# A change to a kernel

A Trainium2 kernel in Tile. Each change is traced through the code before it is run; then its result is given, and at the end why.

## The inputs

From the reference program:

~~~python
D_MODEL = 1024
BATCH = 1
SEQ = 256
DEPTH = 1
CHUNK = 64
N_HEADS_A = 4
HEAD_DIM_A = 64
WIDTH_A = N_HEADS_A * 2 * HEAD_DIM_A
Q_BLOCK = 128
N_HEADS_B = 8
HEAD_DIM_B = 64
WIDTH_B = N_HEADS_B * HEAD_DIM_B
N_PREV_CHUNKS = 8
REL_CLIP = 128
IN_COLS = 3 * WIDTH_A + 3 * WIDTH_B + 2 * D_MODEL
N_EXPERTS = 32
TOP_K = 4
D_FF = 1024
SWIGLU_ALPHA = 1.702
SWIGLU_LIMIT = 7.0
EXPERT_BLOCK = 128
DEEPNORM_ALPHA = (2 * DEPTH) ** 0.25
DEEPNORM_BETA = (8 * DEPTH) ** -0.25
LN_EPS = 1e-5
kernel_name = "hybrid_diffattn_chunkband_moe_deepnorm"
_drawn_inputs = setup_inputs
def setup_inputs(seed: int = 0) -> dict:
    key = jax.random.key(seed)
    ks = jax.random.split(key, 24)
    L, D, E, F = DEPTH, D_MODEL, N_EXPERTS, D_FF
    nrm = lambda k, shape: jax.random.normal(k, shape, jnp.float32)
    col_scale = np.ones((IN_COLS,), np.float32)
    col_scale[2 * WIDTH_A:3 * WIDTH_A] = DEEPNORM_BETA
    col_scale[3 * WIDTH_A + 2 * WIDTH_B:3 * WIDTH_A + 3 * WIDTH_B] = DEEPNORM_BETA
    return {
        "x": nrm(ks[0], (BATCH, SEQ, D)),
        "ln_in_g": 1.0 + 0.05 * nrm(ks[1], (D,)),
        "ln_in_b": 0.02 * nrm(ks[2], (D,)),
        "w_in": nrm(ks[3], (L, D, IN_COLS)) * (D ** -0.5) * jnp.asarray(col_scale),
        "b_gate": 0.02 * nrm(ks[4], (L, 2 * D)),
        "lambda_q1": 0.1 * nrm(ks[5], (L, HEAD_DIM_A)),
        "lambda_k1": 0.1 * nrm(ks[6], (L, HEAD_DIM_A)),
        "lambda_q2": 0.1 * nrm(ks[7], (L, HEAD_DIM_A)),
        "lambda_k2": 0.1 * nrm(ks[8], (L, HEAD_DIM_A)),
        "subln_w": 1.0 + 0.05 * nrm(ks[9], (L, 2 * HEAD_DIM_A)),
        "rel_bias": 0.1 * nrm(ks[10], (L, N_HEADS_B, 2 * REL_CLIP + 1)),
        "w_branch_a": nrm(ks[11], (L, WIDTH_A, D)) * (WIDTH_A ** -0.5) * DEEPNORM_BETA,
        "w_branch_b": nrm(ks[12], (L, WIDTH_B, D)) * (WIDTH_B ** -0.5) * DEEPNORM_BETA,
        "w_out": nrm(ks[13], (L, D, D)) * (D ** -0.5) * DEEPNORM_BETA,
        "ln1_g": 1.0 + 0.05 * nrm(ks[14], (L, D)),
        "ln1_b": 0.02 * nrm(ks[15], (L, D)),
        "w_router": nrm(ks[16], (L, D, E)) * (D ** -0.5),
        "b_router": 0.01 * nrm(ks[17], (L, E)),
        "w_exp_in": nrm(ks[18], (L, E, D, 2 * F)) * (D ** -0.5) * DEEPNORM_BETA,
        "b_exp_in": 0.01 * nrm(ks[19], (L, E, 2 * F)),
        "w_exp_out": nrm(ks[20], (L, E, F, D)) * (F ** -0.5) * DEEPNORM_BETA,
        "b_exp_out": 0.01 * nrm(ks[21], (L, E, D)),
        "ln2_g": 1.0 + 0.05 * nrm(ks[22], (L, D)),
        "ln2_b": 0.02 * nrm(ks[23], (L, D)),
    }
def setup_inputs(seed=0):
    import zlib
    import numpy as np
    out = dict(_drawn_inputs(seed))
    spreads = {}
    factors = {'b_gate': 8.0,
     'lambda_q1': 200.0,
     'lambda_k1': 4.376,
     'lambda_q2': 5.276,
     'lambda_k2': 7.898,
     'subln_w': 5.985,
     'rel_bias': 8.0,
     'w_branch_b': 3.266,
     'b_router': 21.388,
     'b_exp_in': 26.34,
     'b_exp_out': 8.0,
     'ln2_b': 2.913}
    for name, (base, spread) in spreads.items():
        noise = np.random.default_rng([zlib.crc32(name.encode()), seed]).standard_normal(out[name].shape)
        drawn = base * np.exp(spread * noise) if base else spread * noise
        out[name] = __import__('jax').numpy.asarray(drawn.astype(out[name].dtype))
    for name, factor in factors.items():
        out[name] = (out[name] * factor).astype(out[name].dtype)
    return out
~~~

## The kernel

This version passes the check below. Parts that the changes do not touch are left out, as marked.

~~~python
import math
from contextlib import ExitStack
import concourse.bass as bass
import concourse.tile as tile
from concourse import mybir
from concourse.masks import make_identity
from concourse._compat import with_exitstack
F32 = mybir.dt.float32
F32R = mybir.dt.float32r
BF16 = mybir.dt.bfloat16
I32 = mybir.dt.int32
AF = mybir.ActivationFunctionType
ALU = mybir.AluOpType
AX = mybir.AxisListType
ET = mybir.EngineType
PSUM = bass.MemoryType.PSUM
DRAM = bass.MemoryType.DRAM
P = 128
D = 1024
S = 256
NT = S // P
KC = D // P
HA = 4
HB = 8
DH = 64
NE = 32
FF = 1024
CAP = 64
REL = 128
LN_EPS = 1e-5
ALPHA = 2.0 ** 0.25
LAM_INIT = 0.8 - 0.6 * math.exp(-0.3 * 0)
SW_ALPHA = 1.702
SW_LIMIT = 7.0
NEG = -1e30
# ... lines 36 to 43 left out
):
    nc = tc.nc
    V, A, G, T = nc.vector, nc.scalar, nc.gpsimd, nc.tensor
    const = ctx.enter_context(tc.tile_pool(name="const", bufs=1))
    ring_a = ctx.enter_context(tc.tile_pool(name="ring_a", bufs=5))
    dram = ctx.enter_context(tc.tile_pool(name="dram", bufs=1, space=DRAM))
    es_late, es_heads, es_early = ExitStack(), ExitStack(), ExitStack()
    keep = ctx.enter_context(tc.tile_pool(name="keep", bufs=1))
    late = es_late.enter_context(tc.tile_pool(name="late", bufs=1, side="right"))
    heads = es_heads.enter_context(tc.tile_pool(name="heads", bufs=1, side="right"))
    early = es_early.enter_context(tc.tile_pool(name="early", bufs=1, side="right"))
    ps = ctx.enter_context(tc.tile_pool(name="ps", bufs=1, space=PSUM))
    n_bank = dict.fromkeys(("sc", "po", "mm", "tr"), 0)
    def bank(shape, name, tag):
        n_bank[tag] += 1
        return ps.tile(shape, F32, name=name, tag=f"{tag}{n_bank[tag] % 2}")
    def wslot(pool, name):
        return pool.tile([P, 4096], F32, name=name, tag="w")
    n_turn = [0]
    def turn_by_turn(shape, name):
        n_turn[0] += 1
        return keep.tile(shape, F32, name=name, tag=f"f{n_turn[0] % 4}")
    def row_on_all(v, n=D):
        return bass.AP(tensor=v.tensor, offset=v.offset, ap=[[0, P], [1, n]])
    w_in_v = w_in[0].rearrange("(k p) c -> p k c", p=P)
    def load_w_in(c, parts=1):
        w = wslot(ring_a, f"win{c}").rearrange("p (k c) -> p k c", k=KC)
        n = KC // parts
        for k in range(0, KC, n):
            nc.sync.dma_start(w[:, k:k + n, :], w_in_v[:, k:k + n, c * 512:(c + 1) * 512])
        return w
    def evac(i, dst, src):
        if i % 2:
            A.copy(dst, src)
            return None
        return V.tensor_copy(dst, src)
    pows = []
    def rsqrt_eps(pool, var, shape, name):
        ve = pool.tile(shape, F32, name=f"{name}_ve", tag="rs_ve", bufs=2)
        V.tensor_scalar(ve, var, LN_EPS, None, op0=ALU.add)
        r = pool.tile(shape, F32, name=f"{name}_r", tag="rs_r", bufs=2)
        pows.append(G.tensor_tensor(r, ve, nhalf[:, :shape[1]], op=ALU.pow))
        return r
    def ln_stats(halves, name, done=0):
        st = const.tile([P, 2, 6], F32, name=f"{name}_st", tag="ln_st", bufs=2)
        for j in range(2):
            V.bn_stats(st[:, j, :], halves[j])
        mv = const.tile([P, 2], F32, name=f"{name}_mv", tag="ln_mv", bufs=2)
        V.bn_aggr(mv, st)
        return mv[:, 0:1], rsqrt_eps(const, mv[:, 1:2], [P, 1], name)
    def ln_apply(halves, mu, r, g, b, dst):
        for j in range(2):
            c = slice(j * 512, (j + 1) * 512)
            V.scalar_tensor_tensor(dst[:, c], halves[j], mu, g[j], op0=ALU.subtract, op1=ALU.mult)
        for j in range(2):
            c = slice(j * 512, (j + 1) * 512)
            last = V.scalar_tensor_tensor(dst[:, c], dst[:, c], r, b[j], op0=ALU.mult, op1=ALU.add)
        return last
    def two(ap):
        return [ap[:, j * 512:(j + 1) * 512] for j in range(2)]
    def split(hi, lo, src):
        A.copy(hi, src)
        return V.tensor_tensor(lo, src, hi, op=ALU.subtract)
    W_TAGS = (late, ("w_hi", 4), ("w_lo", 4))
    A_TAGS = (heads, ("oaT0", 1), ("oaT1", 1))
    B_TAGS = (heads, ("obT0", 1), ("obT1", 1))
    F_TAGS = (keep, ("f0", 1), ("f1", 1))
    def split_w(src, name, tags=W_TAGS, eng=V):
        got = []
        n = src.shape[1]
        step = n // 2 if tags is W_TAGS else n
        for k in range(0, n, step):
            part = src[:, k:k + step, :]
            hi, lo = [tags[0].tile(list(part.shape), F32R, name=f"{name}_{k}_{i}", tag=t, bufs=bufs)
                      for i, (t, bufs) in enumerate(tags[1:])]
            A.copy(hi, part)
            (eng[k // step % len(eng)] if isinstance(eng, tuple) else eng).tensor_tensor(lo, part, hi, op=ALU.subtract)
            got += [(hi[:, i, :], lo[:, i, :]) for i in range(step)]
        return got
    def mm3(dst, a, b, first, last):
        T.matmul(dst, a[0], b[0], start=first, stop=False)
        T.matmul(dst, a[0], b[1], start=False, stop=False)
        return T.matmul(dst, a[1], b[0], start=False, stop=last)
    ident = const.tile([P, P], F32, name="ident")
    nhalf = const.tile([P, 8], F32, name="nhalf")
    ones_row = const.tile([1, P], F32, name="ones_row")
    hr = [[keep.tile([P, 512], F32, name=f"hr{t}{j}", tag=f"t{2 * t + j}") for j in range(2)] for t in range(NT)]
    va = early.tile([P, NT, 512], F32, name="va")
    def stay_warm(n, tag="tr1"):
        pw = ps.tile([P, P], F32, name="warm", tag=tag)
        for _ in range(n):
            T.matmul(pw, ident, ident, start=True, stop=True)
# ... lines 136 to 138 left out
    gb_in = early.tile([4, 512], F32, name="gb_in", tag="obs")
# ... lines 140 to 144 left out
    rb = early.tile([HB, 2 * REL + 1], F32, name="rb")
    bg_row = early.tile([16, P], F32, name="bg_row")
    subw = early.tile([P, 1], F32, name="subw")
    lamv = early.tile([1, 4, DH], F32, name="lamv")
    wr = early.tile([P, KC, NE], F32, name="wr")
    br = early.tile([1, NE], F32, name="br")
    gb1 = early.tile([2 * KC, P], F32, name="gb1")
    be_f = early.tile([P, 512], F32, name="be_f", tag="be_f")
# ... lines 153 to 159 left out
    gb2 = const.tile([16, P], F32, name="gb2")
# ... lines 161 to 169 left out
    A.activation(ones_row, ones_row, AF.Exp, scale=0.0)
    stay_warm(8)
    sel = late.tile([4, 4, P], F32R, name="sel", tag="hT_lo")
    V.tensor_copy(sel, ident[0:4, 0:4, None].to_broadcast([4, 4, P]))
    gbs = [late.tile([4, 512], F32R, name=f"gbs{i}", tag=f"mg{i}") for i in range(2)]
# ... lines 175 to 181 left out
    hT = (const.tile([P, KC, S], F32R, name="hT_hi", tag="h1"), late.tile([P, KC, S], F32R, name="hT_lo", tag="hT_lo"))
    stats = [ln_stats(two(xt[0]), "ln0_0")]
    def centre(t, j):
        c = slice(j * 512, (j + 1) * 512)
        V.scalar_tensor_tensor(hr[t][j], xt[t][:, c], stats[t][0], gb[0][j], op0=ALU.subtract, op1=ALU.mult)
    def finish(t, j):
        V.scalar_tensor_tensor(hr[t][j], hr[t][j], stats[t][1], gb[1][j], op0=ALU.mult, op1=ALU.add)
    def turn(t, kk):
        pt = bank([P, 4, P], f"ht{t}_{kk}", "tr")
        for j in range(4):
            T.transpose(pt[:, j, :], hr[t][kk][:, j * P:(j + 1) * P], ident)
        hi, lo_ = [h[:, kk * 4:kk * 4 + 4, t * P:(t + 1) * P] for h in hT]
        A.copy(hi, pt)
        return lambda: V.tensor_tensor(lo_, pt, hi, op=ALU.subtract)
    pm_va = [bank([P, 512], f"pR2_{t}", "mm") for t in range(NT)]
    ws = {}
    def rows_part(t, k2):
        for a, b in ((0, 0), (1, 0), (0, 1)):
            for k in range(k2, k2 + 2):
                T.matmul(pm_va[t], hT[a][:, k, t * P:(t + 1) * P], ws[k2][k % 2][b],
                         start=(k == 0 and a == 0 and b == 0), stop=(k == KC - 1 and b == 1))
    def split_va(k2, tags, eng):
        ws[k2] = split_w(w_va[:, k2:k2 + 2, :], f"w2_{k2}", tags, eng)
# ... lines 205 to 228 left out
    qa = early.tile([P, HA, S], F32, name="qa")
    ka = early.tile([P, HA, S], F32, name="ka")
    def first_split(u):
        w, c = ((w_qa, 0), (w_ka, 1))[u // 4]
        return split_w(w[:, :, u % 4 * P:(u % 4 + 1) * P], f"w{c}_{u % 4}", (A_TAGS, B_TAGS, W_TAGS, W_TAGS)[u % 4])
    def first_mm(u, ws):
        if u % 2 == 0:
            pm_first.append(bank([P, 2, S], f"pT{u // 4}_{u}", "mm"))
        for k in range(KC):
            mm3(pm_first[-1][:, u % 2, :], ws[k], [h[:, k, :] for h in hT], k == 0, k == KC - 1)
        if u % 2:
            evac(u // 2, (qa, ka)[u // 4][:, u % 4 - 1:u % 4 + 1, :], pm_first[-1])
# ... lines 241 to 250 left out
    bg = const.tile([P, 16], F32, name="bg")
    sub08 = const.tile([P, 1], F32, name="sub08")
    nlam = const.tile([P, 1], F32, name="nlam")
    g1p = early.tile([P, 2 * KC], F32, name="g1p")
    wrg = const.tile([P, KC, NE], F32, name="wrg")
    rows = const.tile([P, 2, NE], F32, name="rows")
    ext = early.tile([HB, 384], F32, name="ext")
# ... lines 258 to 260 left out
    lp = early.tile([1, 2, DH], F32, name="lp")
    V.tensor_tensor(lp, lamv[:, 0::2, :], lamv[:, 1::2, :], op=ALU.mult)
    ls = early.tile([1, 2], F32, name="ls")
    V.tensor_reduce(ls, lp, axis=AX.X, op=ALU.add)
    le = early.tile([1, 2], F32, name="le")
    A.activation(le, ls, AF.Exp)
    l1 = early.tile([1, 1], F32, name="l1")
    V.tensor_tensor(l1, le[:, 0:1], le[:, 1:2], op=ALU.subtract)
    l2 = early.tile([1, 1], F32, name="l2")
    V.tensor_scalar(l2, l1, LAM_INIT, -1.0, op0=ALU.add, op1=ALU.mult)
    def small_1():
        pt = bank([P, 16 + 2 * KC + 1], "small", "tr")
        T.transpose(pt[:, 0:16], bg_row, ident[0:16, 0:16])
        T.transpose(pt[:, 16:16 + 2 * KC], gb1, ident[0:2 * KC, 0:2 * KC])
        T.matmul(pt[:, 16 + 2 * KC:], ones_row, l2, start=True, stop=True)
        V.tensor_copy(bg, pt[:, 0:16])
        V.tensor_copy(g1p, pt[:, 16:16 + 2 * KC])
        V.tensor_copy(nlam, pt[:, 16 + 2 * KC:])
    row = early.tile([1, 2, NE], F32, name="row")
    def small_2():
        V.tensor_tensor(wrg, wr, g1p[:, 0:KC, None].to_broadcast([P, KC, NE]), op=ALU.mult)
        pt = bank([1, 2, NE], "rows_ps", "tr")
        for i in range(2):
            for k in range(KC):
                T.matmul(pt[:, i, :], g1p[:, i * KC + k:i * KC + k + 1], wr[:, k, :],
                         start=(k == 0), stop=(k == KC - 1))
        V.tensor_scalar(row[:, 0, :], pt[:, 0, :], -1.0, None, op0=ALU.mult)
        V.tensor_tensor(row[:, 1, :], pt[:, 1, :], br, op=ALU.add)
    def small_3():
        pt = bank([P, 2, NE], "rows_all", "tr")
        T.matmul(pt, ones_row, row, start=True, stop=True)
        V.tensor_copy(rows, pt)
    ltri = const.tile([P, P], BF16, name="ltri")
    ones_b = const.tile([P, P], BF16, name="ones_b")
    ones_f = early.tile([P, P], F32, name="ones_f", tag="osq")
# ... lines 296 to 303 left out
    bias_a = early.tile([P, HA, S], F32, name="bias_a")
# ... lines 305 to 307 left out
    ext_d = dram.tile([HB, 384], F32, name="ext_d")
    bias_b = early.tile([P, HB, S], F32, name="bias_b")
# ... lines 310 to 319 left out
    W_COLS = (3, 4, 5, 9, 6, 7, 8)
    w_of, split_of, pm_of = {}, {}, {}
    def load_next():
        c = W_COLS[len(w_of)]
        w_of[c] = load_w_in(c)
    def prep(u):
        c, i = W_COLS[u // 4], u % 4
        src = w_of[c][:, 2 * i:2 * i + 2, :] if c == 5 else w_of[c][:, :, i * P:(i + 1) * P]
        split_of[u] = split_w(src, f"w{c}_{i}", eng=(V, G) if u in ON_POOL else V)
        if i == 3 and len(w_of) < len(W_COLS):
            load_next()
# ... lines 331 to 358 left out
    def lazily(pool, shape, name, tag, dt=F32):
        got = []
        def get():
            if not got:
                got.append(pool.tile(shape, dt, name=name, tag=tag))
            return got[0]
        return get
# ... lines 366 to 369 left out
    def gates(i):
        return gate_tiles[i]()
    oaT = [heads.tile([P, HA, S], F32R, name=f"oaT{i}", tag=f"oaT{i}") for i in range(2)]
    obT = [lazily(heads, [P, 4, S], f"obT{i}", f"obT{i}", F32R) for i in range(2)]
    class Probabilities:
        def __init__(self, name, t, bias):
            self.name, self.t, self.n, self.bias = name, t, (t + 1) * P, bias
            self.mx = early.tile([P, 2, 4], F32, name=f"{name}_mx{t}", tag="mx", bufs=2)
            self.sm = early.tile([P, 2, 4], F32, name=f"{name}_sm{t}", tag="sm", bufs=2)
            self.pr, self.pm = None, {}
        def multiply(self, qT, kT, j0, hb, kind):
            t, n = self.t, self.n
            pm = [bank([P, hb, n], f"{self.name}_s{t}_{j0}_{c}", kind) for c in range(2)]
            for j in range(hb):
                for c in range(2):
                    T.matmul(pm[c][:, j, :], qT[c * 64:c * 64 + 64, j0 + j, t * P:(t + 1) * P],
                             kT[c * 64:c * 64 + 64, j0 + j, 0:n], start=True, stop=True)
            self.pm[j0] = pm
# ... lines 388 to 401 left out
        def exps(self, j0, hb):
            for c in range(2):
                for j in range(j0, j0 + hb):
                    A.activation(self.pr[c][:, j, :], self.pr[c][:, j, :], AF.Exp, bias=self.mx[:, c, j:j + 1],
                                 accum_out=self.sm[:, c, j:j + 1])
        def sums(self):
            self.rs = early.tile([P, 2, 4], F32, name=f"{self.name}_rs{self.t}", tag="rsum", bufs=2)
            V.reciprocal(self.rs, self.sm)
    n_T = [0]
    def transposed(src, name, by=None):
        m = len(src)
        n_T[0] += 1
        dst = late.tile([P, m, P], F32, name=name, tag=f"mg{n_T[0] % 2}")
        for i in range(0, m, 4):
            pt = bank([P, 4, P], f"{name}_ps{i}", "tr")
            for j in range(4):
                T.transpose(pt[:, j, :], src[i + j], ident)
            evac(1 if m == 4 else i // 4, dst[:, i:i + 4, :], pt)
        return [dst[:, i, :] for i in range(m)]
# ... lines 421 to 423 left out
    aT, o_a, pT = {}, {}, {0: [], 1: []}
    def differences(t):
        p = pa[t]
        p.sums()
        rl = early.tile([P, 4], F32, name=f"rl{t}", tag="rl", bufs=2)
        V.tensor_scalar(rl, p.rs[:, 1, :], nlam, None, op0=ALU.mult)
        for h in range(HA):
            V.tensor_scalar(p.pr[1][:, h, :], p.pr[1][:, h, :], rl[:, h:h + 1], None, op0=ALU.mult)
        for h in range(HA):
            V.scalar_tensor_tensor(p.pr[0][:, h, :], p.pr[0][:, h, :], p.rs[:, 0, h:h + 1], p.pr[1][:, h, :],
                                   op0=ALU.mult, op1=ALU.add)
    def turn_a(t):
        aT[t] = transposed([pa[t].pr[0][:, h, kc * P:(kc + 1) * P] for kc in range(t + 1) for h in range(HA)], f"aT{t}")
    def values_a(t):
# ... lines 438 to 442 left out
        o = early.tile([P, HA, P], F32, name=f"oas{t}", tag="oas")
        sq = early.tile([P, P], F32, name=f"osq{t}", tag="osq")
        ss = early.tile([P, HA], F32, name=f"oss{t}", tag="oss", bufs=2)
# ... lines 446 to 448 left out
        ms = early.tile([P, HA], F32, name=f"oms{t}", tag="oms", bufs=2)
        V.tensor_scalar(ms, ss, 1.0 / P, None, op0=ALU.mult)
        o_a[t] = o, rsqrt_eps(early, ms, [P, HA], f"rms{t}")
    def norm_a(t):
        o, r = o_a[t]
        V.tensor_tensor(o, o, r[:, :, None].to_broadcast([P, HA, P]), op=ALU.mult)
    def finish_a(t):
        o, r = o_a[t]
        pt = bank([P, HA, P], f"oaT_ps{t}", "tr")
        for h in range(HA):
            T.transpose(pt[:, h, :], o[:, h, :], ident)
        full = early.tile([P, HA, P], F32, name=f"oaf{t}", tag="oas")
        V.tensor_scalar(full, pt, sub08, None, op0=ALU.mult)
        A.copy(oaT[0][:, :, t * P:(t + 1) * P], full)
        G.tensor_tensor(oaT[1][:, :, t * P:(t + 1) * P], full, oaT[0][:, :, t * P:(t + 1) * P], op=ALU.subtract)
    be_rest = [be_f]
    def split_be(i):
        be_p = early.tile([P, 512], BF16, name=f"be_p{i}", tag="be_p", bufs=3)
        G.tensor_copy(be_p, be_rest[i])
        G.dma_start(be_d[i], be_p)
        if i < 2:
            be_n = early.tile([P, 512], F32, name=f"be_f{i}", tag=("obs", "be_f")[i])
            G.tensor_tensor(be_n, be_rest[i], be_p, op=ALU.subtract)
            be_rest.append(be_n)
    def turn_b(t, n):
        pT[t] += transposed([pb[t].pr[c][:, j, n * P:(n + 1) * P] for j in range(4) for c in range(2)], f"bT{t}_{n}")
    def divide_b(t):
        p = pb[t]
        p.sums()
        for c in range(2):
            G.tensor_tensor(p.pr[c], p.pr[c], p.rs[:, c, :, None].to_broadcast([P, 4, p.n]), op=ALU.mult)
    def values_b(t):
        po = bank([P, 4, P], f"ob{t}", "po")
        for j in range(4):
            for kc in range(t + 1):
                for c in range(2):
                    h = 2 * j + c
                    T.matmul(po[c * 64:c * 64 + 64, j, :], vb()[:, kc, h * DH:(h + 1) * DH], pT[t][kc * 8 + h],
                             start=(kc == 0), stop=(kc == t))
        split(obT[0]()[:, :, t * P:(t + 1) * P], obT[1]()[:, :, t * P:(t + 1) * P], po)
    def new_b():
        pb.extend(Probabilities("b", t, lambda c, j0, hb, o: bias_v[:, c, j0:j0 + hb, S - 1 - o::-1]) for t in range(NT))
    be_d = dram.tile([3, P, 512], BF16, name="be_d")
    ON_POOL = range(5, 10)
# ... lines 493 to 517 left out
    for _ in range(5):
# ... lines 519 to 539 left out
    obT = [o() for o in obT]
    def load_rows(src, rows, name, ring):
        w = wslot(ring, name).rearrange("p (k c) -> p k c", k=4)
        nc.sync.dma_start(w, src[rows:rows + 512, :].rearrange("(k p) c -> p k c", p=P))
        return w
    wba = load_rows(w_branch_a[0], 0, "wba", ring_a)
    wbb = load_rows(w_branch_b[0], 0, "wbb", ring_a)
    mid = ctx.enter_context(tc.tile_pool(name="mid", bufs=1))
    ring_b = ctx.enter_context(tc.tile_pool(name="ring_b", bufs=2))
    wo = [load_rows(w_out[0], i * 512, f"wo{i}", ring_a) for i in range(2)]
    g1_b = [mid.tile([P, 512], F32, name=f"g1_{n}", tag=f"t{4 + n}") for n in range(2)]
    b1_b = [mid.tile([P, 512], F32, name=f"b1_{n}", tag=f"t{6 + n}") for n in range(2)]
# ... lines 552 to 554 left out
    mgT_lo = late.tile([P, KC, S], F32R, name="mgT_lo", tag="hT_lo")
    mgT = ([late.tile([P, 4, S], F32R, name=f"mgT_hi{i}", tag=f"mg{i}") for i in range(2)],
# ... lines 557 to 568 left out
        V.tensor_tensor(full, full, g, op=ALU.add)
        split(*[m[i // 4][:, i % 4:i % 4 + 2, :] for m in mgT], full)
    es_heads.close()
    ring_d = ctx.enter_context(tc.tile_pool(name="ring_d", bufs=1))
    r1 = [keep.tile([P, D], F32, name=f"r1_{t}", tag=f"f{2 + t}") for t in range(NT)]
    pm = [[bank([P, 512], f"mo{t}_{n}", ("po", "sc")[n]) for t in range(NT)] for n in range(2)]
    def w_out_part(n, t, kk, ws):
        first, last = ((0, KC - 1), (4 + 2 * t, 3))[n]
        for k in range(kk, kk + len(ws)):
            mm3(pm[n][t], [m[k // 4][:, k % 4, t * P:(t + 1) * P] for m in mgT], ws[k - kk], k == first, k == last)
    def residual(n, t):
        c = slice(n * 512, (n + 1) * 512)
        V.scalar_tensor_tensor(r1[t][:, c], hr[t][n], ALPHA, pm[n][t], op0=ALU.mult, op1=ALU.add)
    slots = const.tile([P, 2, CAP], F32, name="slots")
    G.iota(slots, pattern=[[0, 2], [1, CAP]], base=1, channel_multiplier=0, allow_small_or_imprecise_dtypes=True)
    sel_be = const.tile([3 * NE, NE], BF16, name="sel_be")
    for i in range(3):
        V.tensor_copy(sel_be[i * NE:(i + 1) * NE, :], ident[i * NE:(i + 1) * NE, i * NE:(i + 1) * NE])
    alpha_id = const.tile([P, P], F32, name="alpha_id")
    V.tensor_scalar(alpha_id, ident, ALPHA, None, op0=ALU.mult)
    gate = const.tile([P, NT, NE], F32, name="gate")
    mask = const.tile([P, NT, NE], BF16, name="mask")
    mask_f = const.tile([P, NT, NE], F32, name="mask_f")
    rank = const.tile([P, NT, NE], F32, name="rank")
    lg = const.tile([P, NT, NE], F32, name="lg")
    cnt = const.tile([1, NE], I32, name="cnt")
    top = const.tile([P, NT, 8], F32, name="top")
    first = const.tile([P, NT, 8], F32, name="first")
# ... lines 597 to 600 left out
    def residual_sum(t, q):
        T.matmul(acc[t][q // 2][:, q % 2 * 256:q % 2 * 256 + 256], alpha_id, h1[:, t, q * 256:(q + 1) * 256],
                 start=(q % 2 == 0), stop=False)
    def turn_r(t, kk):
        pt = bank([P, 4, P], f"rt{t}_{kk}", "tr")
        for j in range(4):
            T.transpose(pt[:, j, :], r1[t][:, (kk * 4 + j) * P:(kk * 4 + j + 1) * P], ident)
        A.copy(rT[kk][:, :, t * P:(t + 1) * P], pt)
    def logits_part(t, kk):
        for k in range(kk * 4, kk * 4 + 4):
            T.matmul(pl[:, t, :], rT[kk][:, k % 4, t * P:(t + 1) * P], wrg[:, k, :], start=(k == 0), stop=(k == KC - 1))
    def logits(t, mu, rs):
        V.scalar_tensor_tensor(lg[:, t, :], rows[:, 0, :], mu, pl[:, t, :], op0=ALU.mult, op1=ALU.add)
        V.scalar_tensor_tensor(lg[:, t, :], lg[:, t, :], rs, rows[:, 1, :], op0=ALU.mult, op1=ALU.add)
    def choose(t):
        V.max(top[:, t, :], lg[:, t, :])
        V.tensor_copy(first[:, t, 0:4], top[:, t, 0:4])
        rep = const.tile([P, NE], F32, name=f"rep{t}", tag="rep", bufs=2)
        V.match_replace(rep, first[:, t, :], lg[:, t, :], 3e38)
        V.tensor_scalar(mask[:, t, :], rep, 3e38, None, op0=ALU.is_equal)
        V.tensor_scalar(mask_f[:, t, :], rep, 3e38, None, op0=ALU.is_equal)
    def ranks(t):
        if t:
            T.matmul(pr[:, 1, :], ones_b, mask[:, 0, :], start=True, stop=False)
        T.matmul(pr[:, t, :], ltri, mask[:, t, :], start=(t == 0), stop=True)
        V.scalar_tensor_tensor(rank[:, t, :], pr[:, t, :], 1.0, mask_f[:, t, :], op0=ALU.add, op1=ALU.mult)
    def gate_exp(t):
        nmax = const.tile([P, 1], F32, name=f"nmax{t}", tag="nmax", bufs=2)
        V.tensor_scalar(nmax, top[:, t, 0:1], -1.0, None, op0=ALU.mult)
        ex = const.tile([P, NE], F32, name=f"ex{t}", tag="ex", bufs=2)
        A.activation(ex, lg[:, t, :], AF.Exp, bias=nmax)
        return ex
    def gate_values(t, ex):
        V.tensor_tensor(ex, ex, mask_f[:, t, :], op=ALU.mult)
        sm = const.tile([P, 1], F32, name=f"gs{t}", tag="gs", bufs=2)
        V.tensor_reduce(sm, ex, axis=AX.X, op=ALU.add)
        rs = const.tile([P, 1], F32, name=f"gr{t}", tag="gr", bufs=2)
        V.reciprocal(rs, sm)
        V.tensor_scalar(gate[:, t, :], ex, rs, None, op0=ALU.mult)
    def onehot(e, t, oh, rk):
        V.tensor_scalar(oh[:, t, :], slots[:, 0, :], rk, None, op0=ALU.is_equal)
    def gather_part(t, px, oh):
        for n in range(2):
            T.matmul(px[n * 64:(n + 1) * 64, :], oh[:, t, :], h1[:, t, n * 512:(n + 1) * 512],
                     start=(t == 0), stop=(t == NT - 1))
    def h1_centre(t, j, mu):
        c = slice(j * 512, (j + 1) * 512)
        V.scalar_tensor_tensor(h1[:, t, c], r1[t][:, c], mu, g1_b[j], op0=ALU.subtract, op1=ALU.mult)
    def h1_finish(t, j, rs):
        c = slice(j * 512, (j + 1) * 512)
        V.scalar_tensor_tensor(h1[:, t, c], h1[:, t, c], rs, b1_b[j], op0=ALU.mult, op1=ALU.add)
    def wo_src(n, kk):
        return wo[kk // 4][:, kk % 4:kk % 4 + 2, n * 512:(n + 1) * 512]
    def bn(t, j):
        V.bn_stats(st[:, t, j, :], r1[t][:, j * 512:(j + 1) * 512])
    def aggregate(t):
        mv = const.tile([P, 2], F32, name=f"ln1_mv{t}", tag="ln_mv", bufs=2)
        V.bn_aggr(mv, st[:, t])
        return mv[:, 0:1], rsqrt_eps(const, mv[:, 1:2], [P, 1], f"ln1_{t}")
    def normal_on_pool(dst, src, m, g, b, name):
        shift = const.tile([P, 1], F32, name=name, tag="shift")
        V.scalar_tensor_tensor(shift, m[0], -1.0, m[1], op0=ALU.mult, op1=ALU.mult)
        A.activation(dst, src, AF.Identity, bias=shift, scale=m[1])
        G.tensor_tensor(dst, dst, g, op=ALU.mult)
        G.tensor_tensor(dst, dst, b, op=ALU.add)
    st = const.tile([P, NT, 2, 6], F32, name="ln1_st")
    in_order = ExitStack()
# ... lines 668 to 670 left out
    for kk in range(0, KC, 2):
# ... lines 672 to 678 left out
        if kk == 0:
            parts = const.tile([P, 2, 2, 512], F32R, name="wo1_6", tag="h1")
# ... lines 681 to 689 left out
    m0 = aggregate(0)
    w_out_part(1, 1, 6, ws1[6])
    h1 = const.tile([P, NT, D], F32, name="h1", tag="h1")
    for j in range(2):
        h1_centre(0, j, m0[0])
    for j in range(2):
        h1_finish(0, j, m0[1])
    w_out_part(1, 1, 4, ws1[4])
    rT = [keep.tile([P, 4, S], F32, name=f"rT{i}", tag=f"f{i}") for i in range(2)]
# ... lines 699 to 709 left out
    m1 = aggregate(1)
    logits(0, *m0)
    choose(0)
    normal_on_pool(h1[:, 1, 512:], r1[1][:, 512:], m1, g1_b[1], b1_b[1], "ln1_shift")
    ex0 = gate_exp(0)
    h1_centre(1, 0, m1[0])
    logits_part(1, 0)
    logits_part(1, 1)
    ranks(0)
    acc = [[bank([P, 512], f"acc{t}{n}", ("po", "sc")[t]) for n in range(2)] for t in range(NT)]
    residual_sum(0, 0)
    residual_sum(0, 1)
    residual_sum(0, 2)
    logits(1, *m1)
    oh = mid.tile([P, NT, CAP], F32, name="oh0_0", tag="t4")
# ... lines 725 to 743 left out
    ring_c = ctx.enter_context(tc.tile_pool(name="ring_c", bufs=2, side="right"))
    order = (ring_b,) * 2 + (ring_a,) * 3 + (ring_d,) + (ring_a,) * 2 + (ring_c,) * 2
    n_piece = [0]
    def piece(name):
        n_piece[0] += 1
        return wslot(order[(n_piece[0] - 1) % len(order)], name)
    be = keep.tile([3 * NE, 2 * FF], BF16, name="be", tag="f0")
    G.dma_start(be, be_d.rearrange("i (e a) c -> (i e) (a c)", e=NE))
    def load_in(e):
        w1 = []
        for i in range(4):
            w = piece(f"w1_{e}_{i}").rearrange("p (k f) -> p k f", k=2)
            nc.sync.dma_start(w, w_exp_in[0, e, i * 256:(i + 1) * 256, :].rearrange("(p k) f -> p k f", k=2))
            w1.append(w)
        return w1
    def load_out(e):
        w2 = []
        for i in range(2):
            w = piece(f"w2_{e}_{i}").rearrange("p (k f) -> p k f", k=4)
            src = w_exp_out[0, e, i * 512:(i + 1) * 512, :].rearrange("(p k) f -> p k f", k=4)
            n = 2 if e == NE - 1 and i else 4
            for k in range(0, 4, n):
                nc.sync.dma_start(w[:, k:k + n, :], src[:, k:k + n, :])
            w2.append(w)
        return w2
    def output_biases():
        beo = keep.tile([NE, D], F32, name="beo", tag="f2")
        G.dma_start(beo, b_exp_out[0])
        pg = ps.tile([NE, NT, P], F32, name="gT_ps", tag="tr0")
        for t in range(NT):
            T.transpose(pg[:, t, :], gate[:, t, :], ident)
        gateT = mid.tile([NE, NT, P], F32, name="gateT", tag="t7")
        V.tensor_copy(gateT, pg)
        for t in range(NT):
            for n in range(2):
                T.matmul(acc[t][n], gateT[:, t, :], beo[:, n * 512:(n + 1) * 512], start=False, stop=False)
    def shifted(e, b):
        if b == 0:
            return [rank[:, t, e:e + 1] for t in range(NT)]
        rk = const.tile([P, NT, 1], F32, name=f"rk{e}_{b}", tag="rk", bufs=2)
        V.tensor_scalar(rk, rank[:, :, e:e + 1], -float(CAP * b), None, op0=ALU.add)
        return [rk[:, t, :] for t in range(NT)]
    def onehots(e, b, rk):
        oh = mid.tile([P, NT, CAP], F32, name=f"oh{e}_{b}", tag="t7" if b else "t6")
        for t in range(NT):
            onehot(e, t, oh, rk[t])
        return oh
    def gated(e, rk, og):
        for t in range(NT):
            dst, src = (og[:, t, 1, :], slots[:, 0, :]) if e % 2 else (og[:, t, 0::2, :], slots)
            V.tensor_scalar(dst, src, rk[t], gate[:, t, e:e + 1], op0=ALU.is_equal, op1=ALU.mult)
    def gated_twice(e, b, rk, og):
        for t in range(NT):
            V.tensor_scalar(og[:, t], slots, rk[t], gate[:, t, e:e + 1], op0=ALU.is_equal, op1=ALU.mult)
    def gather_rows(e, b, oh):
        px = ps.tile([P, 512], F32, name=f"px{e}_{b}", tag="tr0")
        for t in range(NT):
            gather_part(t, px, oh)
        return gathered(e, b, px)
    def gathered(e, b, px):
        xr = keep.tile([P, 512], F32, name=f"xr{e}_{b}", tag="t0")
        A.copy(xr, px)
        return xr
    def scatter_matrices(e, og, last=False):
        pst = ps.tile([P, 2, NT, P], F32, name=f"pst{e}", tag="tr0" if last else "tr1")
        for n in range(2):
            for t in range(NT):
                T.transpose(pst[:, n, t, :], og[:, t, n:n + 2, :].rearrange("p a b -> p (a b)"), ident)
        st = mid.tile([P, 2, NT, P], F32, name=f"st{e}", tag="t4")
        V.tensor_copy(st, pst)
        return st
    def scatter_matrix(e, b, og, st):
        pst = ps.tile([P, NT, P], F32, name=f"pstx{e}_{b}", tag="tr0")
        for t in range(NT):
            T.transpose(pst[:, t, :], og[:, t].rearrange("p a b -> p (a b)"), ident)
        V.tensor_copy(st, pst)
    def gather_T(e, b, xr):
        pt = ps.tile([P, 4, P], F32, name=f"pxt{e}_{b}", tag="tr0")
        xv = xr.rearrange("r (i p j) -> r i j p", p=P, j=2)
        for m in range(4):
            T.transpose(pt[:, m, :], xv[:, m // 2, m % 2, :], ident)
        xe = (mid if b else keep).tile([P, KC, CAP], F32, name=f"xe{e}_{b}", tag="t7" if b else "t1")
        A.copy(xe.rearrange("p (n m) s -> p n m s", n=2), pt.rearrange("p m (n s) -> p n m s", n=2))
        return xe
    def spread(i):
        pb = ps.tile([P, 512], F32, name=f"gb2_{i}", tag="tr0")
        for c in range(4):
            T.matmul(pb[:, c * P:(c + 1) * P], ident[0:16, i * 4 + c:i * 4 + c + 1].to_broadcast([16, P]), gb2,
                     start=True, stop=True)
        A.copy((g2, b2)[i // 2][i % 2], pb)
    def gemm1(e, b, xe, w1):
        gu = [ps.tile([P, 512], F32, name=f"gu{e}_{b}_{i}", tag=f"mm{i}") for i in range(2)]
        for k in range(KC):
            if e == NE - 1 and b == 0 and k == KC - 2:
                spread(0)
            for i in range(2):
                for half in range(2):
                    f = i * FF + half * 512
                    T.matmul(gu[i][half * 64:half * 64 + 64, :], xe[:, k, :], w1[k // 2][:, k % 2, f:f + 512],
                             start=(k == 0), stop=False)
        for i in range(2):
            for half in range(2):
                f = i * FF + half * 512
                T.matmul(gu[i][half * 64:half * 64 + 64, :], sel_be[:, e:e + 1].to_broadcast([3 * NE, CAP]),
                         be[:, f:f + 512], start=False, stop=True)
        return gu
    def act(e, b, gu):
        both = keep.tile([P, 2, 512], F32, name=f"gu{e}_{b}", tag="f1")
        g, u = both[:, 0, :], both[:, 1, :]
        sg = keep.tile([P, 512], F32, name=f"sg{e}_{b}", tag="t2")
        V.tensor_scalar(g, gu[0], SW_LIMIT, None, op0=ALU.min)
        A.activation(sg, g, AF.Sigmoid, scale=SW_ALPHA)
        V.tensor_scalar(u, gu[1], SW_LIMIT, -SW_LIMIT, op0=ALU.min, op1=ALU.max)
        V.scalar_tensor_tensor(u, u, 1.0, g, op0=ALU.add, op1=ALU.mult)
        V.tensor_tensor(u, u, sg, op=ALU.mult)
        return u
    def act_T(e, b, a, last=False):
        pt = ps.tile([P, 4, P], F32, name=f"pt{e}_{b}", tag="mm0" if last else "tr0" if b else "tr1")
        av = a.rearrange("r (p q) -> r q p", q=4)
        for q in range(4):
            T.transpose(pt[:, q, :], av[:, q, :], ident)
        aT = (mid if b else keep).tile([P, 4, P], F32, name=f"aTe{e}_{b}", tag="t0" if last else "t7" if b else "t3")
        A.copy(aT, pt)
        return aT
    def gemm2(e, b, aT, w2, swap, between=None, last=False):
        py = ps.tile([P, 512], F32, name=f"py{e}_{b}", tag="mm1" if last else "tr0" if b else "tr1")
        for half in range(2):
            if half and between:
                between()
            for q in range(4):
                for n in range(2):
                    m = n ^ swap
                    T.matmul(py[m * 64:m * 64 + 64, :], aT[:, q, half * 64:half * 64 + 64],
                             w2[half][:, q, n * 512:(n + 1) * 512],
                             start=(half == 0 and q == 0), stop=(half == 1 and q == 3))
        return py
    def results(e, y, py):
        for m in range(2):
            copy = (A.copy, A.copy if e == NE - 1 else V.tensor_copy)[m]
            copy(y[m * 64:m * 64 + 64, m ^ (e % 2), :], py[m * 64:m * 64 + 64, :])
    def scatter(st, y, last=False):
        for t in range(NT):
            for n in range(2):
                T.matmul(acc[t][n], st[:, n, t, :], y[:, n, :], start=False, stop=last)
    def extra(e, b, w1, w2):
        own = keep.tile([P, D], F32, name=f"own{e}_{b}", tag="f2")
        y = own[:, 0:512]
        og = own[:, 512:768].rearrange("p (t a s) -> p t a s", t=NT, a=2)
        st = own[:, 768:1024].rearrange("p (t s) -> p t s", t=NT)
        rk = shifted(e, b)
        xe = gather_T(e, b, gather_rows(e, b, onehots(e, b, rk)))
        gated_twice(e, b, rk, og)
        gu = gemm1(e, b, xe, w1)
        a = act(e, b, gu)
        scatter_matrix(e, b, og, st)
        py = gemm2(e, b, act_T(e, b, a), w2, 0)
        A.copy(y, py)
        for t in range(NT):
            for n in range(2):
                r = slice(n * 64, n * 64 + 64)
                T.matmul(acc[t][n], st[r, t, :], y[r, :], start=False, stop=False)
    xe = gather_T(0, 0, gathered(0, 0, px))
    residual_sum(1, 3)
    aT_last = []
    for e in range(NE):
        more = e + 1 < NE
        if e < NE - 1:
            w1 = load_in(e)
            if e == NE - 2:
                w1_last = load_in(e + 1)
        else:
            w1 = w1_last
        w2_before, w2 = w2 if e else None, load_out(e)
        n_e = nc.values_load(cnt[0:1, e:e + 1], engines=[ET.PE, ET.Activation, ET.DVE], min_val=0, max_val=S)
        with tc.If(n_e > CAP):
            extra(e, 1, w1, w2)
            with tc.If(n_e > 2 * CAP):
                extra(e, 2, w1, w2)
                with tc.If(n_e > 3 * CAP):
                    extra(e, 3, w1, w2)
        if e and more:
            results(e - 1, y, py)
        if e % 2 == 0:
            if e:
                prev = (st, y)
            og = mid.tile([P, NT, 3, CAP], F32, name=f"og{e}", tag="t5")
            y = keep.tile([P, 2, 512], F32, name=f"y{e}", tag="f3")
        if not more:
            g2 = two(keep.tile([P, D], F32, name="g2", tag="f2"))
            b2 = [mid.tile([P, 512], F32, name=f"b2_{n}", tag=f"t{6 + n}") for n in range(2)]
        gated(e, shifted(e, 0), og)
        oh = onehots(e + 1, 0, shifted(e + 1, 0)) if more else None
        gu = gemm1(e, 0, xe, w1)
        a = act(e, 0, gu)
        xr = gather_rows(e + 1, 0, oh) if more else None
        if not more:
            spread(1)
            def between():
                aT_last.append(act_T(e, 0, a, True))
                spread(2)
            py = gemm2(e - 1, 0, aT, w2_before, 0, between)
            results(e - 1, y, py)
            spread(3)
        if e % 2:
            st = scatter_matrices(e, og, not more)
        elif e:
            scatter(*prev)
            if e == 12:
                output_biases()
        aT = act_T(e, 0, a) if more else aT_last[0]
        if more:
            xe = gather_T(e + 1, 0, xr)
        if e != NE - 2:
            py = gemm2(e, 0, aT, w2, e % 2, last=not more)
    results(NE - 1, y, py)
    scatter(st, y, last=True)
    r2 = piece("r2")[:, 0:2 * D].rearrange("p (t n c) -> p t n c", t=NT, n=2)
    m0 = ln_stats(acc[0], "ln2_0")
    normal_on_pool(r2[:, 0, 0], acc[0][0], m0, g2[0], b2[0], "ln2_shift")
    nc.sync.dma_start(out[0, 0:P, 0:512], r2[:, 0, 0])
    m1 = ln_stats(acc[1], "ln2_1")
    for t, n in ((0, 1), (1, 0), (1, 1)):
        m = (m0, m1)[t]
        V.scalar_tensor_tensor(r2[:, t, n], acc[t][n], m[0], g2[n], op0=ALU.subtract, op1=ALU.mult)
        V.scalar_tensor_tensor(r2[:, t, n], r2[:, t, n], m[1], b2[n], op0=ALU.mult, op1=ALU.add)
        nc.sync.dma_start(out[0, t * P:(t + 1) * P, n * 512:(n + 1) * 512], r2[:, t, n])
    in_order.close()
_INS = ["x", "ln_in_g", "ln_in_b", "w_in", "b_gate", "lambda_q1", "lambda_k1", "lambda_q2", "lambda_k2",
        "subln_w", "rel_bias", "w_branch_a", "w_branch_b", "w_out", "ln1_g", "ln1_b",
        "w_router", "b_router", "w_exp_in", "b_exp_in", "w_exp_out", "b_exp_out", "ln2_g", "ln2_b"]
_OUTS = [((1, 256, 1024), "float32")]
def kernel(**inputs):
# ... lines 976 to 982 left out
    for name in _INS:
        a = _np.ascontiguousarray(inputs[name])
        arrays[f"in_{name}_dram"] = a
        args.append(nc.dram_tensor(f"in_{name}_dram", a.shape, _mybir.dt.from_np(a.dtype), kind="ExternalInput").ap())
    for i, (shape, dtype) in enumerate(_OUTS):
        dt = _mybir.dt.from_np(_np.dtype(dtype))
        args.append(nc.dram_tensor(f"out_{i}_dram", shape, dt, kind="ExternalOutput").ap())
# ... lines 990 to 995 left out
~~~

## The check

Each version is built for the chip and then run in the instruction-level simulator with its race detector on. The run must end, and the outputs must be finite and agree with the reference within bounds. A version can fail by a data race, a semaphore race, a deadlock, NaN or inf, wrong values, a read of memory that it has not written, or a refusal by the build. The simulator fills memory that was never written with NaN and refuses most reads of bytes that still belong to an earlier tile. Tile gives a tile its slot at its first write; tiles of one tag take their slots in the order in which the code first writes them, while other ready work may be reordered; a deadlock over slots is found when the kernel is built.

## Change 1, to the kernel above

~~~diff
--- before.py
+++ after.py
@@ -652,18 +652,18 @@
     def wo_src(n, kk):
         return wo[kk // 4][:, kk % 4:kk % 4 + 2, n * 512:(n + 1) * 512]
     def bn(t, j):
-        V.bn_stats(st[:, t, j, :], r1[t][:, j * 512:(j + 1) * 512])
-    def aggregate(t):
-        mv = const.tile([P, 2], F32, name=f"ln1_mv{t}", tag="ln_mv", bufs=2)
+        V.bn_stats(ln1_st[:, t, j, :], r1[t][:, j * 512:(j + 1) * 512])
+    def aggregate(t, st, name):
+        mv = const.tile([P, 2], F32, name=f"{name}_mv{t}", tag="ln_mv", bufs=2)
         V.bn_aggr(mv, st[:, t])
-        return mv[:, 0:1], rsqrt_eps(const, mv[:, 1:2], [P, 1], f"ln1_{t}")
+        return mv[:, 0:1], rsqrt_eps(const, mv[:, 1:2], [P, 1], f"{name}_{t}")
     def normal_on_pool(dst, src, m, g, b, name):
         shift = const.tile([P, 1], F32, name=name, tag="shift")
         V.scalar_tensor_tensor(shift, m[0], -1.0, m[1], op0=ALU.mult, op1=ALU.mult)
         A.activation(dst, src, AF.Identity, bias=shift, scale=m[1])
         G.tensor_tensor(dst, dst, g, op=ALU.mult)
         G.tensor_tensor(dst, dst, b, op=ALU.add)
-    st = const.tile([P, NT, 2, 6], F32, name="ln1_st")
+    ln1_st = const.tile([P, NT, 2, 6], F32, name="ln1_st", tag="ln1_st")
     in_order = ExitStack()
     in_order.enter_context(tc.manual_schedule(engines={ET.PE, ET.DVE, ET.Activation, ET.Pool}))
     ws = {kk: split_w(wo_src(0, kk), f"wo0_{kk}") for kk in (0, 2)}
@@ -687,7 +687,7 @@
         w_out_part(1, 0, kk, ws1[kk])
     residual(1, 0)
     bn(0, 1)
-    m0 = aggregate(0)
+    m0 = aggregate(0, ln1_st, "ln1")
     w_out_part(1, 1, 6, ws1[6])
     h1 = const.tile([P, NT, D], F32, name="h1", tag="h1")
     for j in range(2):
@@ -707,7 +707,7 @@
     residual(1, 1)
     turn_r(1, 1)
     bn(1, 1)
-    m1 = aggregate(1)
+    m1 = aggregate(1, ln1_st, "ln1")
     logits(0, *m0)
     choose(0)
     normal_on_pool(h1[:, 1, 512:], r1[1][:, 512:], m1, g1_b[1], b1_b[1], "ln1_shift")
@@ -761,9 +761,9 @@
         for i in range(2):
             w = piece(f"w2_{e}_{i}").rearrange("p (k f) -> p k f", k=4)
             src = w_exp_out[0, e, i * 512:(i + 1) * 512, :].rearrange("(p k) f -> p k f", k=4)
-            n = 2 if e == NE - 1 and i else 4
-            for k in range(0, 4, n):
-                nc.sync.dma_start(w[:, k:k + n, :], src[:, k:k + n, :])
+            n = 512 if e == NE - 1 and i else D
+            for c in range(0, D, n):
+                nc.sync.dma_start(w[:, :, c:c + n], src[:, :, c:c + n])
             w2.append(w)
         return w2
     def output_biases():
@@ -804,8 +804,8 @@
         xr = keep.tile([P, 512], F32, name=f"xr{e}_{b}", tag="t0")
         A.copy(xr, px)
         return xr
-    def scatter_matrices(e, og, last=False):
-        pst = ps.tile([P, 2, NT, P], F32, name=f"pst{e}", tag="tr0" if last else "tr1")
+    def scatter_matrices(e, og):
+        pst = ps.tile([P, 2, NT, P], F32, name=f"pst{e}", tag="tr1")
         for n in range(2):
             for t in range(NT):
                 T.transpose(pst[:, n, t, :], og[:, t, n:n + 2, :].rearrange("p a b -> p (a b)"), ident)
@@ -834,8 +834,9 @@
     def gemm1(e, b, xe, w1):
         gu = [ps.tile([P, 512], F32, name=f"gu{e}_{b}_{i}", tag=f"mm{i}") for i in range(2)]
         for k in range(KC):
-            if e == NE - 1 and b == 0 and k == KC - 2:
-                spread(0)
+            if e == NE - 1 and b == 0 and k in (2, 4, 6):
+                for i in {2: (0,), 4: (1, 2), 6: (3,)}[k]:
+                    spread(i)
             for i in range(2):
                 for half in range(2):
                     f = i * FF + half * 512
@@ -857,19 +858,17 @@
         V.scalar_tensor_tensor(u, u, 1.0, g, op0=ALU.add, op1=ALU.mult)
         V.tensor_tensor(u, u, sg, op=ALU.mult)
         return u
-    def act_T(e, b, a, last=False):
-        pt = ps.tile([P, 4, P], F32, name=f"pt{e}_{b}", tag="mm0" if last else "tr0" if b else "tr1")
+    def act_T(e, b, a):
+        pt = ps.tile([P, 4, P], F32, name=f"pt{e}_{b}", tag="tr0" if b else "tr1")
         av = a.rearrange("r (p q) -> r q p", q=4)
         for q in range(4):
             T.transpose(pt[:, q, :], av[:, q, :], ident)
-        aT = (mid if b else keep).tile([P, 4, P], F32, name=f"aTe{e}_{b}", tag="t0" if last else "t7" if b else "t3")
+        aT = (mid if b else keep).tile([P, 4, P], F32, name=f"aTe{e}_{b}", tag="t7" if b else "t3")
         A.copy(aT, pt)
         return aT
-    def gemm2(e, b, aT, w2, swap, between=None, last=False):
-        py = ps.tile([P, 512], F32, name=f"py{e}_{b}", tag="mm1" if last else "tr0" if b else "tr1")
+    def gemm2(e, b, aT, w2, swap):
+        py = ps.tile([P, 512], F32, name=f"py{e}_{b}", tag="tr0" if b else "tr1")
         for half in range(2):
-            if half and between:
-                between()
             for q in range(4):
                 for n in range(2):
                     m = n ^ swap
@@ -877,14 +876,29 @@
                              w2[half][:, q, n * 512:(n + 1) * 512],
                              start=(half == 0 and q == 0), stop=(half == 1 and q == 3))
         return py
+    def gemm2_last(e, aT, w2):
+        py = [ps.tile([P, 512], F32, name=f"py{e}_{n}", tag=f"mm{n}") for n in range(2)]
+        for half in range(2):
+            for n in range(2):
+                for q in range(4):
+                    m = q % 2
+                    T.matmul(py[n][m * 64:m * 64 + 64, :], aT[:, q, half * 64:half * 64 + 64],
+                             w2[half][:, q, n * 512:(n + 1) * 512],
+                             start=(half == 0 and q < 2), stop=(half == 1 and q > 1))
+        return py
     def results(e, y, py):
         for m in range(2):
-            copy = (A.copy, A.copy if e == NE - 1 else V.tensor_copy)[m]
-            copy(y[m * 64:m * 64 + 64, m ^ (e % 2), :], py[m * 64:m * 64 + 64, :])
-    def scatter(st, y, last=False):
+            copy = (A.copy, V.tensor_copy)[m]
+            copy(y[m * 64:m * 64 + 64, 0 if e == NE - 2 else m ^ (e % 2), :], py[m * 64:m * 64 + 64, :])
+    def scatter(st, y):
         for t in range(NT):
             for n in range(2):
-                T.matmul(acc[t][n], st[:, n, t, :], y[:, n, :], start=False, stop=last)
+                T.matmul(acc[t][n], st[:, n, t, :], y[:, n, :], start=False, stop=False)
+    def scatter_halves(st, y):
+        for t in range(NT):
+            for n in range(2):
+                r = slice(n * 64, n * 64 + 64)
+                T.matmul(acc[t][n], st[r, t, :], y[r, :], start=False, stop=False)
     def extra(e, b, w1, w2):
         own = keep.tile([P, D], F32, name=f"own{e}_{b}", tag="f2")
         y = own[:, 0:512]
@@ -898,22 +912,12 @@
         scatter_matrix(e, b, og, st)
         py = gemm2(e, b, act_T(e, b, a), w2, 0)
         A.copy(y, py)
-        for t in range(NT):
-            for n in range(2):
-                r = slice(n * 64, n * 64 + 64)
-                T.matmul(acc[t][n], st[r, t, :], y[r, :], start=False, stop=False)
+        scatter_halves(st, y)
     xe = gather_T(0, 0, gathered(0, 0, px))
     residual_sum(1, 3)
-    aT_last = []
     for e in range(NE):
         more = e + 1 < NE
-        if e < NE - 1:
-            w1 = load_in(e)
-            if e == NE - 2:
-                w1_last = load_in(e + 1)
-        else:
-            w1 = w1_last
-        w2_before, w2 = w2 if e else None, load_out(e)
+        w1, w2 = load_in(e), load_out(e)
         n_e = nc.values_load(cnt[0:1, e:e + 1], engines=[ET.PE, ET.Activation, ET.DVE], min_val=0, max_val=S)
         with tc.If(n_e > CAP):
             extra(e, 1, w1, w2)
@@ -921,52 +925,69 @@
                 extra(e, 2, w1, w2)
                 with tc.If(n_e > 3 * CAP):
                     extra(e, 3, w1, w2)
-        if e and more:
+        if e:
             results(e - 1, y, py)
         if e % 2 == 0:
             if e:
                 prev = (st, y)
-            og = mid.tile([P, NT, 3, CAP], F32, name=f"og{e}", tag="t5")
+            og = mid.tile([P, NT, 3, CAP] if e < NE - 2 else [P, 2, NT, 2, CAP], F32, name=f"og{e}", tag="t5")
             y = keep.tile([P, 2, 512], F32, name=f"y{e}", tag="f3")
         if not more:
             g2 = two(keep.tile([P, D], F32, name="g2", tag="f2"))
             b2 = [mid.tile([P, 512], F32, name=f"b2_{n}", tag=f"t{6 + n}") for n in range(2)]
-        gated(e, shifted(e, 0), og)
+        if e < NE - 2:
+            gated(e, shifted(e, 0), og)
+        else:
+            gated_twice(e, 0, shifted(e, 0), og[:, e % 2])
         oh = onehots(e + 1, 0, shifted(e + 1, 0)) if more else None
         gu = gemm1(e, 0, xe, w1)
         a = act(e, 0, gu)
         xr = gather_rows(e + 1, 0, oh) if more else None
-        if not more:
-            spread(1)
-            def between():
-                aT_last.append(act_T(e, 0, a, True))
-                spread(2)
-            py = gemm2(e - 1, 0, aT, w2_before, 0, between)
-            results(e - 1, y, py)
-            spread(3)
-        if e % 2:
-            st = scatter_matrices(e, og, not more)
+        if e >= NE - 2:
+            if more:
+                scatter(*prev)
+                st = mid.tile([P, 2, NT, P], F32, name=f"st{e}", tag="t4")
+            scatter_matrix(e, 0, og[:, e % 2], st[:, e % 2])
+        elif e % 2:
+            st = scatter_matrices(e, og)
         elif e:
             scatter(*prev)
             if e == 12:
                 output_biases()
-        aT = act_T(e, 0, a) if more else aT_last[0]
+        if not more:
+            scatter_halves(st[:, 0], y[:, 0, :])
+        aT = act_T(e, 0, a)
         if more:
             xe = gather_T(e + 1, 0, xr)
-        if e != NE - 2:
-            py = gemm2(e, 0, aT, w2, e % 2, last=not more)
-    results(NE - 1, y, py)
-    scatter(st, y, last=True)
+            py = gemm2(e, 0, aT, w2, e % 2 if e < NE - 2 else 0)
+    py = gemm2_last(NE - 1, aT, w2)
+    y = [keep.tile([P, 512], F32, name=f"y_last{n}", tag=f"t{n}") for n in range(2)]
+    bs = const.tile([P, NT, 2, 6], F32, name="ln2_st", tag="ln1_st")
+    for n in range(2):
+        A.copy(y[n][:, 0:256], py[n][:, 0:256])
+        V.tensor_copy(y[n][:, 256:], py[n][:, 256:])
+        for t in range(NT):
+            T.matmul(acc[t][n], st[:, 1, t, :], y[n], start=False, stop=True)
+        if n == 0:
+            for t in range(NT):
+                V.bn_stats(bs[:, t, n, :], acc[t][n])
     r2 = piece("r2")[:, 0:2 * D].rearrange("p (t n c) -> p t n c", t=NT, n=2)
-    m0 = ln_stats(acc[0], "ln2_0")
-    normal_on_pool(r2[:, 0, 0], acc[0][0], m0, g2[0], b2[0], "ln2_shift")
-    nc.sync.dma_start(out[0, 0:P, 0:512], r2[:, 0, 0])
-    m1 = ln_stats(acc[1], "ln2_1")
+    m = []
+    for t in range(NT):
+        V.bn_stats(bs[:, t, 1, :], acc[t][1])
+        m.append(aggregate(t, bs, "ln2"))
+    def centred(t, n):
+        V.scalar_tensor_tensor(r2[:, t, n], acc[t][n], m[t][0], g2[n], op0=ALU.subtract, op1=ALU.mult)
+    def finished(t, n):
+        V.scalar_tensor_tensor(r2[:, t, n], r2[:, t, n], m[t][1], b2[n], op0=ALU.mult, op1=ALU.add)
+    def store(t, n):
+        nc.sync.dma_start(out[0, t * P:(t + 1) * P, n * 512:(n + 1) * 512], r2[:, t, n])
+    normal_on_pool(r2[:, 0, 0], acc[0][0], m[0], g2[0], b2[0], "ln2_shift")
+    store(0, 0)
     for t, n in ((0, 1), (1, 0), (1, 1)):
-        m = (m0, m1)[t]
-        V.scalar_tensor_tensor(r2[:, t, n], acc[t][n], m[0], g2[n], op0=ALU.subtract, op1=ALU.mult)
-        V.scalar_tensor_tensor(r2[:, t, n], r2[:, t, n], m[1], b2[n], op0=ALU.mult, op1=ALU.add)
-        nc.sync.dma_start(out[0, t * P:(t + 1) * P, n * 512:(n + 1) * 512], r2[:, t, n])
+        centred(t, n)
+        finished(t, n)
+        store(t, n)
     in_order.close()
 _INS = ["x", "ln_in_g", "ln_in_b", "w_in", "b_gate", "lambda_q1", "lambda_k1", "lambda_q2", "lambda_k2",
         "subln_w", "rel_bias", "w_branch_a", "w_branch_b", "w_out", "ln1_g", "ln1_b",
~~~

### Trace

1. Hunks in order.
 - `bn`/`aggregate`: the statistics tile becomes an argument; the old one is renamed `ln1_st`, const tag "ln1_st".
 - `load_out`: expert 31's second DMA is split by columns, not by k.
 - `scatter_matrices`: always "tr1".
 - `gemm1`: spreads at k = 2, 4, 6, bank "tr0".
 - `act_T`, `gemm2`: the `last` and `between` forms go.
 - `gemm2_last`: new, banks "mm0", "mm1".
 - `results`: expert 30 goes to index 0; `scatter_halves` is new.
 - Loop: plain loads; experts 30 and 31 use `gated_twice` and `scatter_matrix`, og [P,2,NT,2,CAP] in "t5", st in "t4".
 - Tail: `y_last` in keep "t0"/"t1", `bs` in "ln1_st", regrouped statistics and stores.

2. Statistics names. Does anything still read a rebound `st`? `bn` uses `ln1_st[:, t, j, :]`, and `aggregate` receives its tile in both printed calls. `bs` has shape [P,NT,2,6], the same bytes as `ln1_st`; with one slot its first write waits for `bn_aggr` of `ln1_st`, which ran before the expert loop. `bs[:, t, 0]` is written in the `n == 0` branch for both t, and `bs[:, t, 1]` immediately before `aggregate(t, bs, "ln2")`. Every byte is written before it is read.

3. Weight rings. Expert 31 is pieces 186 to 191 counting from 0; `order` has 10 entries, so piece 190 takes the slot of 180 (`w1_30_0`) and 191 that of 181. Both are last read by gemm1(30). Nothing in gemm1(30) waits on `load_out(31)`, so there is no cycle. `r2` is piece 192, index 2, a ring_a slot from piece 182, also dead after gemm1(30). The split DMA writes `w[:, :, 0:512]` and `w[:, :, 512:1024]`, which together cover the tile with matching source columns.

4. Expert 29 into 30. At e=30 `results(29, y, py)` fills the y28 tile first, then `prev = (st, y)` captures st29 and y28, then names are rebound. Does st30 overwrite st29 in "t4" too early? `scatter(*prev)` is written before `scatter_matrix(30, ...)`, whose V copy is the first write of st30; the slot is released by that scatter. y30 in "f3" is first written by `results(30)` at e=31, later still. og30 takes 2*2*2*64 = 512 floats, 2 KiB; "t5" already held `g1_1` [P,512] of 2 KiB, so no growth.

5. Expert 30 arithmetic. `gated_twice` writes `og[:, 0][:, t]`, [P,2,64], with gate times one-hot twice. Its transpose gives st[:,0,t,:] with rows 0-63 and 64-127 equal. gemm2(30) has swap 0: rows n*64 hold columns n*512. `results(30)` copies both row halves to `y[:, 0, :]`. `scatter_halves(st[:, 0], y[:, 0, :])` multiplies rows n*64.. into acc[t][n]. The right half reaches the right bank, with both operands starting at partition 0 or 64. `y[:, 1, :]` stays unwritten; no printed line reads it.

6. Overflow blocks at e=31. py30 sits in "tr1" until `results(30)`; `extra` uses "tr0" and "mm" because b is at least 1. Its own tile in "f2" is written before g2's first write, its "t7" tiles before b2's. st30 in "t4" and og30 in "t5" are not touched by `extra`. Nothing live is lost.

7. Spreads. At k=2 spread(0), at k=4 spread(1) then spread(2), at k=6 spread(3), one call each. Could PE stall for ever at spread(2) on "tr0"? It waits for `A.copy` of spread(1), which ACT reaches with only earlier work ahead of it, such as the copies of results(30) and spread(0), whose matmuls precede. The gu groups are in mm0 and mm1, other banks, so the spreads' `start=True` cannot clear their bits. `scatter_matrix(31)` then takes "tr0" after spread(3)'s copy. No cycle.

8. `gemm2_last`. For each py[n], half 0: q=0 starts partitions 0-63, q=1 starts 64-127, q=2 and 3 accumulate; half 1 adds four, with stop on q=2 and q=3. The Trainium skill's PSUM page puts a first matmul's clearing at the bank times the quadrants written, so the q=1 start leaves quadrants 0 and 1 alone. Rows 0-63 get even q, rows 64-127 odd q, and st[:,1,t,:] carries the same matrix in both row halves, so a K=128 product sums the two partials. It equals the former q sum for all 512 columns of n. gu31, the earlier holder of mm0/mm1, is consumed by `act`, on which aT depends.

9. Names: `py31_1` can also be made by `extra(31, 1)`. Is that a clash? Both calls pass an explicit `tag=`, so here the repeated name identifies no slot; the tags differ and the extra's tile is dead. This costs a little confidence.

10. Both engines on py[n]. `A.copy(y[n][:, 0:256], py[n][:, 0:256])` and `V.tensor_copy(y[n][:, 256:], py[n][:, 256:])` read one bank in all quadrants. The skill's PSUM page says that ACT and DVE reads of one bank and quadrant collide even at disjoint columns. Does something order them? They read one tile, and Tile serializes any same-bank pair of two engines within a tensor, reads included, so V waits for A. The destination halves are disjoint and together fill y[n].

11. Tail order. PE: all of gemm2_last, acc[0][0], acc[1][0], acc[0][1], acc[1][1]. V: copy y0, bn_stats of acc[0][0] and acc[1][0], copy y1, the rest. Each waits only for earlier work. `y_last0` in "t0" follows xr31 (read at e=30); `y_last1` in "t1" follows xe31 (read by gemm1(31)); both slots held 2 KiB. The last write of each acc bank has `stop=True`. `normal_on_pool` reads acc[0][0] on ACT after the statistics; V meanwhile takes acc[0][1], another bank, and the Pool operands are all in SBUF.

12. Lines 668-670 and 681-689 are left out, and nothing printed makes the verdict rest on them. No fault remains. The riskiest access is the pair of py[n] reads, closed by the same-bank serialization of step 10; a smaller doubt is the repeated name. The forecast is that the version passes.

Verdict before the run: it passes the check (chance of passing: 86 in 100).

### Result

The version passed the check.

## Why change 1 passed

A near version read memory that it had not written, or went out of bounds:

~~~text
RuntimeError: Attempt to read data for sbuf tensor y30_15533 (id: 1540) accessed memory that's potentially conflicting with
  - y28_14686 (line 934, id: 1465)
~~~

From that version to this one:

~~~diff
--- before.py
+++ after.py
@@ -890,5 +890,5 @@
         for m in range(2):
             copy = (A.copy, V.tensor_copy)[m]
-            copy(y[m * 64:m * 64 + 64, m ^ (e % 2), :], py[m * 64:m * 64 + 64, :])
+            copy(y[m * 64:m * 64 + 64, 0 if e == NE - 2 else m ^ (e % 2), :], py[m * 64:m * 64 + 64, :])
     def scatter(st, y):
         for t in range(NT):
~~~

The riskiest place is expert 30's result tile. Earlier pairs share one `y`: with `m ^ (e % 2)` the even expert fills rows 0-63 of index 0 and rows 64-127 of index 1, and the odd expert fills the other two quarters, so all of `y` is written before `scatter(*prev)`. After the change expert 31 goes to the `y_last` tiles, so y30 receives expert 30 alone, and `scatter_halves(st[:, 0], y[:, 0, :])` reads rows 0-63 and rows 64-127, both at index 0.

The passing version uses `0 if e == NE - 2 else m ^ (e % 2)`, which puts both row halves there. The near version keeps `m ^ (e % 2)`: at e = 30, m = 1 this is 1, so rows 64-127 of index 0 have no writer. Both tiles have tag "f3" with one slot, so those bytes still belong to the earlier tile. The message names this pair: a read of y30 that conflicts with y28. That the read is the `n == 1` matmul of `scatter_halves` is likely, since the message names no instruction.

The deciding rule, refusal of a read of another tile's bytes, is the checker's, shown by the message. Index and rows come from the code.

On a chip. No chip run of this version is shown, and a pass in the simulator leaves that open.

The trace in hindsight. The forecast was right. Step 5 decided it: it pairs "`results(30)` copies both row halves to `y[:, 0, :]`" with the rows that `scatter_halves` reads, the point where the near version fails. Step 12 ranked the two reads of `py[n]` as riskiest instead.

Step 2 is false in "both printed calls": `aggregate` has three printed call sites, two with `ln1_st` and one with `bs`. The pass settles step 9's doubt for the simulator: `py31_1` occurs twice without a refusal. Step 11 is incomplete in "follows xr31 (read at e=30)": at e = 31 the blocks `extra(31, b)` write their own `xr` tiles to "t0" after that one, and these too are read before `y_last0` is written. Step 12 sets aside lines as left out, but the diff prints 668, 669 and 687 to 689 of them as context.

To carry over. When a change takes one of two experts out of a shared result tile, list which row half and index each remaining copy writes, and compare that with every slice the new matmul reads.
